# A change to a kernel

A Trainium2 kernel in Tile. Each change is traced through the code before it is run; then its result is given, and at the end why.

## The inputs

From the reference program:

~~~python
D_MODEL = 2048
BATCH = 1
SEQ = 256
DEPTH = 1
A_HEADS = 8
A_HEAD_DIM = 128
A_WIDTH = A_HEADS * A_HEAD_DIM
MOBA_BLOCK = 256
MOBA_TOPK = 3
MOBA_QBLOCK = 64
R_HEADS = 4
R_QK_DIM = 256
R_V_DIM = 512
R_QK_WIDTH = R_HEADS * R_QK_DIM
R_V_WIDTH = R_HEADS * R_V_DIM
R_CHUNK = 256
_FF_RAW = -(-8 * D_MODEL // 3)
D_FF = -(-_FF_RAW // 256) * 256
EPS = 1e-6
SEQ_ALIGN = 256
GLA_HEADS = 4
GLA_DK = 128
GLA_DV = 256
GLA_RANK = 16
GLA_TAU = 16.0
GLA_CHUNK = 64
DIFF_HEADS = 4
DIFF_DQK = 128
DIFF_DV = 2 * DIFF_DQK
Q_BLOCK = 128
D_FF_2 = 5632
CONV_W = 3
GLA_QK = GLA_HEADS * GLA_DK
GLA_V = GLA_HEADS * GLA_DV
DIFF_QK = DIFF_HEADS * 2 * DIFF_DQK
DIFF_V = DIFF_HEADS * DIFF_DV
MIX_WIDTH = GLA_V + DIFF_V
IN_SPLITS = (GLA_QK, GLA_QK, GLA_V, GLA_V, GLA_RANK, DIFF_QK, DIFF_QK, DIFF_V)
IN_COLS = sum(IN_SPLITS)
_drawn_inputs = setup_inputs
def setup_inputs(seed=0):
    out = dict(first_inputs(seed))
    for name, value in second_inputs(seed + 1).items():
        if name != "x":
            out[name + "_2"] = value
    return out
def setup_inputs(seed=0):
    import zlib
    import numpy as np
    out = dict(_drawn_inputs(seed))
    spreads = {}
    factors = {'q_norm': 8.0, 'k_norm': 8.0, 'b_alpha_2': 3.052, 'lambda_q1_2': 8.0, 'conv_b_2': 5.383}
    for name, (base, spread) in spreads.items():
        noise = np.random.default_rng([zlib.crc32(name.encode()), seed]).standard_normal(out[name].shape)
        drawn = base * np.exp(spread * noise) if base else spread * noise
        out[name] = __import__('jax').numpy.asarray(drawn.astype(out[name].dtype))
    for name, factor in factors.items():
        out[name] = (out[name] * factor).astype(out[name].dtype)
    return out
~~~

## The kernel

This version passes the check below. Parts that the changes do not touch are left out, as marked.

~~~python
import math
from collections import deque
from contextlib import ExitStack
import numpy as np
import concourse.bass as bass
import concourse.tile as tile
from concourse import bacc, mybir
from concourse.bass_utils import run_bass_kernel_spmd
F32 = mybir.dt.float32
F32R = mybir.dt.float32r
BF16 = mybir.dt.bfloat16
AF = mybir.ActivationFunctionType
ALU = mybir.AluOpType
AX = mybir.AxisListType
P = 128
S = 256
D = 2048
KT = D // P
EPS = 1e-6
FF = 5632
NG = FF // 512
PARTS = ((0, 6), (6, NG))
A_HEADS = 8
R_HEADS = 4
G_HEADS = 4
D_HEADS = 4
LEVELS = (1, 2, 4, 8, 16, 32, 64)
NEG = -1.0e30
SC128 = 128 ** -0.5
SLOTS = 15
LEAD_DMA = 6
LEAD_SPLIT = 3
RAW_BUFS = 4
PART_BUFS = 4
ACC_BUFS = 4
M_BUFS = 4
class Sched:
    def __init__(self, nc, wpool, blocks, room, roomy):
# ... lines 39 to 41 left out
        self.raw, self.parts = {}, {}
# ... lines 43 to 45 left out
        self.work = (deque(), deque())
        self.pre, self.post = [], []
        self.ended = deque()
    def later(self, n, fn):
        self.timed.append((self.now + n, fn))
    @staticmethod
    def cuts(block, n):
        return [slice(0, n)] if block else [slice(0, n // 2), slice(n // 2, n)]
    def load(self, upto):
        while self.n_dma <= min(upto, len(self.blocks) - 1):
            src = self.blocks[self.n_dma]
            n = src.shape[1]
            raw = self.wp.tile([P, 1024], F32, name="wraw", tag="wraw", bufs=RAW_BUFS)
# ... lines 59 to 64 left out
    def split(self, upto):
        nc = self.nc
        if self.hold is not None:
            upto = min(upto, self.hold)
        while self.n_split <= min(upto, len(self.blocks) - 1):
            self.load(self.n_split)
            n = self.blocks[self.n_split].shape[1]
            raw = self.raw.pop(self.n_split)
            if self.n_split in self.roomy:
                both = self.room([P, 2, 1024], F32R, name="wparts")
                hi, lo = both[:, 0], both[:, 1]
            else:
                hi = self.wp.tile([P, 1024], F32R, name="whi", tag="whi", bufs=PART_BUFS)
                lo = self.wp.tile([P, 1024], F32R, name="wlo", tag="wlo", bufs=PART_BUFS)
            for c in self.cuts(self.n_split, n):
                nc.scalar.activation(hi[:, c], raw[:, c], AF.Copy)
                nc.vector.tensor_tensor(lo[:, c], raw[:, c], hi[:, c].bitcast(F32), op=ALU.subtract)
                if self.n_split == 0:
                    self.between()
            self.parts[self.n_split] = (hi, lo)
            self.n_split += 1
    def advance(self, g):
        where = next(g, None)
        if where == "pre":
            self.pre.append(g)
        elif where == "post":
            self.post.append(g)
    def take(self, n=1):
        pre, self.pre = self.pre, []
# ... lines 94 to 98 left out
        post, self.post = self.post, []
# ... lines 100 to 104 left out
    def end(self, banks, cond, fn, *args):
        self.ended.append((banks, cond, fn, args))
    def drain(self, most=0):
        while self.ended:
            banks, cond, fn, args = self.ended[0]
            if not cond():
                if sum(e[0] for e in self.ended) <= most:
                    return
                if not self.step():
                    assert self.timed
                    self.run_timed()
                continue
            self.ended.popleft()
            g = fn(*args)
            if g is not None:
                self.advance(g)
    def run_timed(self):
        self.now += 1
        due = [f for n, f in self.timed if n <= self.now]
        self.timed = deque((n, f) for n, f in self.timed if n > self.now)
        for f in due:
            f()
    def tick(self):
        self.run_timed()
        self.step()
    def step(self):
        some = False
        for w in self.work:
            while w:
                try:
                    next(w[0])
                    some = True
                    break
                except StopIteration:
                    w.popleft()
        return some
    def flush(self):
        self.drain()
        while self.timed or self.pre or self.post:
            for g in [*self.pre, *self.post]:
                (self.pre if g in self.pre else self.post).remove(g)
                self.advance(g)
            self.run_timed()
def body(ctx, tc, A, out):
    nc = tc.nc
    cst = ctx.enter_context(tc.tile_pool(name="cst", bufs=1))
    big = ctx.enter_context(tc.tile_pool(name="big", bufs=SLOTS))
    wpool = ctx.enter_context(tc.tile_pool(name="wpool", bufs=1))
    tmp = ctx.enter_context(tc.tile_pool(name="tmp", bufs=1))
    ps = ctx.enter_context(tc.tile_pool(name="ps", bufs=1, space=bass.MemoryType.PSUM))
    ctx.enter_context(tc.manual_schedule())
    def slot(shape, dt=F32, name="slot"):
        return big.tile(shape, dt, name=name, tag="T8", bufs=SLOTS)
    def t256(name):
        return tmp.tile([P, S], F32, name=name, tag="u", bufs=6)
    def t384(name):
        return tmp.tile([P, 384], F32, name=name, tag="v", bufs=5)
    def t512(name):
        return tmp.tile([P, 512], F32, name=name, tag="w", bufs=7)
    def small(n, name, bufs=2):
        return tmp.tile([P, n], F32, name=name, tag=name, bufs=bufs)
    def mtile():
        return ps.tile([P, 512], F32, name="m", tag="m", bufs=M_BUFS)
    def acc_tile():
        return ps.tile([P, 512], F32, name="acc", tag="acc", bufs=ACC_BUFS)
    late = []
    def const(name, queue=None):
        src = A[name]
        t = cst.tile(list(src.shape), F32, name="c_" + name, tag="c_" + name)
        if queue is None:
            late.append((t, src))
        else:
            queue.dma_start(t, src)
        return t
    def copy(out, in_, scale=None):
        if scale is None:
            nc.scalar.activation(out, in_, AF.Copy)
        else:
            nc.scalar.activation(out, in_, AF.Identity, scale=scale)
    def tt(out, a, b, op):
        nc.vector.tensor_tensor(out, a, b, op=op)
    def ts(out, a, s, op):
        nc.vector.tensor_scalar(out, a, s, None, op0=op)
    def stt(out, a, s, b, op0, op1):
        nc.vector.scalar_tensor_tensor(out, a, s, b, op0=op0, op1=op1)
    def split(hi, lo, src, scale=None):
        copy(hi, src, scale)
        if scale is None:
            tt(lo, src, hi.bitcast(F32), ALU.subtract)
        else:
            stt(lo, src, scale, hi.bitcast(F32), ALU.mult, ALU.subtract)
    def halves(dst, src, scale=None):
        split(dst[:, 0], dst[:, 1], src, scale)
    def total(out, acc):
        t = tmp.tile([P, S], F32, name="t", tag="t", bufs=2)
        copy(t, acc[:, S:])
        tt(out, acc[:, :S], t, ALU.add)
    def pairs(ap, n=2):
        return ap.rearrange("p (a b) -> p a b", a=n)
    xin = [slot([P, 8, S], name="xin") for _ in range(2)]
    g_mix = const("norm_mix", nc.scalar)
    ident = const("ident")
    relm = const("relm")
    gains = {n: const(n) for n in ("norm_ffn", "attn_pre_norm_2", "ffn_pre_norm_2", "gla_norm_2", "diff_norm_2",
                                   "qk_norm", "lams", "conv_w_2", "conv_b_2")}
    ones = cst.tile([P, P], F32, name="ones")
    nc.vector.memset(ones, 1.0)
    warm = cst.tile([P, 1], F32, name="warm")
    nc.scalar.activation(warm, ones[:, 0:1], AF.Square)
    neghalf = cst.tile([P, 32], F32, name="neghalf")
    nc.vector.memset(neghalf, -0.5)
    junk = cst.tile([P, 512], BF16, name="junk")
    tasks = []
    def yes():
        return True
    def chunks(nk, per):
        return [list(range(k, min(k + per, nk))) for k in range(0, nk, per)]
    def T(arr, f, rhs, evac, when=yes):
        Ts([(arr, f)], rhs, [evac], when)
    def Ts(of, rhs, evacs, when=yes):
        ks = chunks(KT, 8)
        blks = [arr[f, :, c[0] * P:(c[-1] + 1) * P] for c in ks for arr, f in of]
        tasks.append(("T", blks, (ks, rhs, evacs, when)))
    def V(arr, g, lhs, evac, cs=range(KT // 2), when=yes, apart=()):
        blks = [arr[g, c].rearrange("p a b -> p (a b)") for c in cs]
        tasks.append(("V", blks, ([(2 * c, 2 * c + 1) for c in cs], lhs, evac, when, apart)))
    def W(arr, order, lhs, evac, evac_tile, hooks):
        order = list(order)
        blks = [arr[h, n] for h in range(2) for n in range(len(order) // 4)]
        tasks.append(("W", blks, (order, lhs, evac, evac_tile, hooks)))
    def C(fn):
        tasks.append(("C", [], fn))
    st = {}
    class Norm:
        def __init__(self, name, n, dim=D):
            self.name, self.n, self.dim = name, n, dim
            self.ready = False
            self.part = cst.tile([P, 2, n], F32, name="p_" + name)
            self.r = cst.tile([P, 2], F32, name="r_" + name)
        def feed(self, src, k, i, out=None):
            n = src.shape[-1]
            nc.scalar.activation(junk[:, :n] if out is None else out, src, AF.Square,
                                 accum_out=self.part[:, k, i:i + 1])
        def close(self, k=None):
            ms = small(2, "ms")
            if k is None:
                nc.vector.tensor_reduce(ms, self.part, axis=AX.X, op=ALU.add)
                root(self.r, ms, self.dim)
            else:
                nc.vector.tensor_reduce(ms[:, :1], self.part[:, k], axis=AX.X, op=ALU.add)
                root(self.r[:, k:k + 1], ms[:, :1], self.dim)
        def spread(self):
            m = bcast(self.r)
            self.bc = tmp.tile([P, S], F32, name="rbc", tag="rbc", bufs=1)
            copy(self.bc, m[:, :S])
            self.ready = True
    def root(out, ms, dim):
        nc.vector.tensor_scalar(ms, ms, 1.0 / dim, EPS, op0=ALU.mult, op1=ALU.add)
        nc.gpsimd.tensor_tensor(out, ms, neghalf[:, :ms.shape[-1]], op=ALU.pow)
    nx, n1, n2, nm, n3, nf = [Norm(n, c) for n, c in (("x", 1), ("x1", 4), ("x2", 4), ("m", 5), ("x3", 4), ("f", 5))]
    def bcast(col2):
        m = mtile()
        for k in range(2):
            nc.tensor.transpose(m[:, k * P:(k + 1) * P], col2[:, k:k + 1].to_broadcast([P, P]), ident)
        return m
    def new_h(key, n=4):
        st[key] = [None] * n
        st[("due", key)] = deque()
    def h_tile(key, f):
        if st[key][f // 4] is None:
            st[key][f // 4] = slot([P, 4, 2, S], F32R, name=key)
        return st[key][f // 4][:, f % 4]
    def make(key, f):
        due = st[("due", key)]
        while due and due[0][0] <= f:
            due.popleft()[1]()
    def step_of(key, f, fn, wait):
        entry = (f, fn)
        due = st[("due", key)]
        due.append(entry)
        def run():
            while any(e is entry for e in due):
                due.popleft()[1]()
        q.later(wait, run)
    def rhs_of(key, ahead=3):
        def rhs(k):
            make(key, k + ahead)
            return st[key][k // 4][:, k % 4]
        return rhs
    def turn(m, srcs, j, n=2):
        for i in range(n):
            for k, src in enumerate(srcs):
                nc.tensor.transpose(m[:, (i * len(srcs) + k) * P:][:, :P], src[:, (n * j + i) * P:][:, :P], ident)
    def turned(key, f0, srcs, use=None, then=None, gain=None, wait=2):
        def part(j):
            def fn():
                m = mtile()
                turn(m, srcs, j)
                f = f0 + 2 * j
                if use is not None:
                    use(f, m)
                    return
                h_tile(key, f)
                dst = st[key][f // 4][:, f % 4:f % 4 + 2]
                if gain is None:
                    split(dst[:, :, 0], dst[:, :, 1], pairs(m))
                else:
                    for i in range(2):
                        halves(dst[:, i], m[:, i * S:(i + 1) * S], gain(f + i))
            return fn
        for j in range(2):
            step_of(key, f0 + 2 * j, part(j), wait + j)
            if then is not None:
                step_of(key, f0 + 2 * j, lambda f=f0 + 2 * j: then(f), wait + j + 1)
    def cols(g, n=512):
        return slice(g * n, (g + 1) * n)
    hx1 = rhs_of("hx1")
    def alloc(key, shape, n=None, dt=F32):
        def fn():
            st[key] = slot(shape, dt, name=key) if n is None else [slot(shape, dt, name=key) for _ in range(n)]
        C(fn)
    st["qks"] = None
    def qk_evac(key, f, base):
        def evac(acc):
            y = st[key][:, f]
            total(y, acc)
            yield "post"
            sq = tmp.tile([P, S], F32, name="sq", tag="sq", bufs=2)
            nc.scalar.activation(sq, y, AF.Square)
            def stats():
                if st["qks"] is None:
                    st["qks"] = mtile()
                for k in range(2):
                    c = base + 2 * f + k
                    nc.tensor.matmul(st["qks"][:, c:c + 1], sq[:, k * P:(k + 1) * P], ones[:, 0:1],
                                     start=True, stop=True)
            q.later(1, stats)
        return evac
    def raw_evac(key, f):
        return lambda acc: total(st[key][:, f], acc)
    alloc("qa", [P, 8, S])
    alloc("ka", [P, 8, S])
    for f in range(8):
        T(A["w_qa"], f, hx1, qk_evac("qa", f, 0))
    for f in range(8):
        T(A["w_ka"], f, hx1, qk_evac("ka", f, 16))
    def attention():
        yield
        yield
        r = nx.r
        r2 = small(2, "r2")
        tt(r2, r, r, ALU.mult)
        f32t = small(32, "qkf", 1)
        ms = small(32, "qkm", 1)
        tt(pairs(ms, 16), pairs(st["qks"][:, :32], 16), r2[:, None, :].to_broadcast([P, 16, 2]), ALU.mult)
        root(f32t, ms, 128)
        gqk = small(1, "gqk", 1)
        stt(gqk, gains["qk_norm"][:, 0:1], SC128, gains["qk_norm"][:, 1:2], ALU.mult, ALU.mult)
        yield
        yield
        tt(pairs(f32t, 16), pairs(f32t, 16), r[:, None, :].to_broadcast([P, 16, 2]), ALU.mult)
        yield
        st["oa"] = [slot([P, 4, 2, S], F32R, name="oa") for _ in range(2)]
        for h in range(A_HEADS):
            m = bcast(f32t[:, 16 + 2 * h:18 + 2 * h])
            kh = t256("kh")
            stt(kh, st["ka"][:, h], gqk, m[:, :S], ALU.mult, ALU.mult)
            yield
            p, rs = yield from softmax_rows(st["qa"][:, h], kh, f32t[:, 2 * h:2 * h + 2], -(2.0 ** -(h + 1)))
            ts(p[:, :P], p[:, :P], rs[:, 0:1], ALU.mult)
            ts(p[:, P:], p[:, P:], rs[:, 1:2], ALU.mult)
            yield
            pt = transpose_rows(p)
            while ("va", h // 4) not in st:
                yield
            yield
            m = mtile()
            va = st["va"]
            nc.tensor.matmul(m[:, :S], va[:, 0, h * P:(h + 1) * P], pt[:, :S], start=True, stop=False)
            nc.tensor.matmul(m[:, P:S], va[:, 1, h * P:(h + 1) * P], pt[:, S:], start=False, stop=True)
            halves(st["oa"][h // 4][:, h % 4], m[:, :S])
            yield
    def softmax_rows(qT, kT, fq, slope):
        m = mtile()
        nc.tensor.matmul(m[:, :P], qT[:, :P], kT[:, :P], start=True, stop=True)
        nc.tensor.matmul(m[:, P:384], qT[:, P:], kT, start=True, stop=True)
        s = t384("s")
        copy(s[:, :P], m[:, :P], fq[:, 0:1])
        copy(s[:, P:], m[:, P:384], fq[:, 1:2])
        stt(s, relm, slope, s, ALU.mult, ALU.add)
        nmx = small(2, "nmx")
        nc.vector.tensor_reduce(nmx[:, 0:1], s[:, :P], axis=AX.X, op=ALU.max, negate=True)
        nc.vector.tensor_reduce(nmx[:, 1:2], s[:, P:], axis=AX.X, op=ALU.max, negate=True)
        yield
        sums = small(2, "sums", 4)
        nc.scalar.activation(s[:, :P], s[:, :P], AF.Exp, bias=nmx[:, 0:1], accum_out=sums[:, 0:1])
        nc.scalar.activation(s[:, P:], s[:, P:], AF.Exp, bias=nmx[:, 1:2], accum_out=sums[:, 1:2])
        rs = small(2, "rs", 4)
        nc.vector.reciprocal(rs, sums)
        return s, rs
    def transpose_rows(p):
        m = mtile()
        nc.tensor.transpose(m[:, :P], p[:, :P], ident)
        nc.tensor.transpose(m[:, P:S], p[:, P:S], ident)
        nc.tensor.transpose(m[:, S:384], p[:, S:384], ident)
        pt = t384("pt")
        copy(pt, m[:, :384])
        return pt
    C(lambda: q.work[0].append(attention()))
    alloc("va", [P, 2, 1024])
    def v_evac(key, g, norm):
        def evac(accs):
            for k in range(2):
                copy(st[key][:, k, cols(g)], accs[k], norm.r[:, k:k + 1])
            yield "pre"
            yield "pre"
            st[(key, g)] = True
        return evac
    for g in range(2):
        V(A["w_va"], g, hx1, v_evac("va", g, nx))
    alloc("qr", [P, 8, S])
    alloc("kr", [P, 8, S])
    for f in range(8):
        T(A["w_qr"], f, hx1, raw_evac("qr", f))
    for f in range(8):
        T(A["w_kr"], f, hx1, raw_evac("kr", f))
    def vr_evac(g):
        def evac(accs):
            if g % 2 == 0:
                st[f"vr{g // 2}"] = slot([P, 2, 2, 512], name="vr")
            dst = st[f"vr{g // 2}"][:, g % 2]
            for k in range(2):
                sm = small(1, "vsum", 4)
                nc.scalar.activation(dst[:, k], accs[k], AF.Identity, scale=nx.r[:, k:k + 1], accum_out=sm)
                mean = small(1, "vmean", 4)
                ts(mean, sm, 1.0 / 512, ALU.mult)
                ts(dst[:, k], dst[:, k], mean, ALU.subtract)
            yield "pre"
            yield "pre"
            st[("vr", g)] = True
        return evac
    zr = cst.tile([P, R_HEADS, 2], F32, name="zr")
# ... lines 447 to 488 left out
    def gr_evac(g):
        def evac(accs):
            sg = []
            for k in range(2):
                sg.append(t512("sg"))
                nc.scalar.activation(sg[k], accs[k], AF.Silu, scale=nx.r[:, k:k + 1])
            yield "pre"
            for k in range(2):
                stt(sg[k], st["z"][k][:, cols(g)], zr[:, g, k:k + 1], sg[k], ALU.mult, ALU.mult)
            turned("orr", 4 * g, sg, wait=1)
        return evac
# ... lines 500 to 502 left out
    def gate_evac(key, func, n):
        def evac(accs):
            st[key] = [t512("gate") for _ in range(2)]
            for k in range(2):
                nc.scalar.activation(st[key][k], accs[k], func, scale=n.r[:, k:k + 1])
        return evac
    def attn_out(accs):
        for k in range(2):
            tt(st["sa"][k], accs[k], st["sa"][k], ALU.mult)
    def ret_out(g):
        def evac(accs):
            sa, sr = st.pop("sa"), st.pop("sr")
            for k in range(2):
                tt(sr[k], accs[k], sr[k], ALU.mult)
                tt(sr[k], sr[k], sa[k], ALU.add)
            turned("mg", 4 * g, sr)
        return evac
# ... lines 520 to 525 left out
    def load_x1():
        st["x1"] = [slot([P, D], name="x1") for _ in range(2)]
        for k in range(2):
            nc.gpsimd.dma_start(st["x1"][k], A["x_rows"][k])
        new_h("hx2")
    def row_add(key, g, norm, gain):
        def evac(accs):
            xs = [st["x1"][k][:, cols(g)] for k in range(2)]
            for k in range(2):
                tt(xs[k], accs[k], xs[k], ALU.add)
            if norm is None:
                return
            yield "pre"
            for k in range(2):
                norm.feed(xs[k], k, g)
            turned(key, 4 * g, xs, gain=lambda f: gains[gain][:, f:f + 1], wait=1)
            if g == 3:
                q.later(1, norm.close)
        return evac
# ... lines 545 to 547 left out
    def ffn_u(j, n):
        def evac(accs):
            sg = st.pop("gate")
            for k in range(2):
                stt(sg[k], accs[k], n.r[:, k:k + 1], sg[k], ALU.mult, ALU.mult)
            turned("act", 4 * j, sg)
        return evac
    for a, b in PARTS:
        C(lambda n=b - a: new_h("act", n))
        for j in range(a, b):
            V(A["w_f1"], j, rhs_of("hx2"), gate_evac("gate", AF.Silu, n1))
            V(A["w_f1"], NG + j, rhs_of("hx2"), ffn_u(j - a, n1))
        if a:
            C(lambda: new_h("hx3"))
        for g in range(4):
            V(A["w_f1o"], g, lambda k, a=a: rhs_of("act")(k - 4 * a),
              row_add("hx3", g, n2 if a else None, "attn_pre_norm_2"), cs=range(2 * a, 2 * b))
    C(lambda: q.later(2, n2.spread))
    hx3 = rhs_of("hx3")
    def scaled_evac(key, f, n):
        def evac(acc):
            y = st[key][:, f]
            total(y, acc)
            tt(y, y, n.bc, ALU.mult)
        return evac
    def ga_evac(acc):
        g = t256("gaT")
        total(g, acc)
        tt(g, g, n2.bc, ALU.mult)
        nc.vector.memset(g[32:33, :], 1.0)
        st["gaT"] = g
        q.work[0].append(gla_scores())
    def gla_scores():
        lmr = slot([P, 12, P], name="lmr")
        nc.gpsimd.dma_start(lmr, A["lm"])
        mk = slot([P, 12, P], name="mk")
        nc.gpsimd.dma_start(mk[:, :8], A["mk"])
        up = mk[:, 8:].rearrange("p a b -> p (a b)")
        nc.gpsimd.dma_start(up, A["w_alpha_up_2"])
        yield
        lm = slot([P, 12, P], F32R, name="lm")
        copy(lm, lmr)
        la = slot([P, 2, 2, 512], F32R, name="la")
        z = [t512("z") for _ in range(2)]
        e = slot([P, 2, 512], name="e")
        for k in range(2):
            m = mtile()
            nc.tensor.matmul(m, st["gaT"][:, k * P:(k + 1) * P], up, start=True, stop=True)
            copy(z[k], m)
            nc.scalar.activation(e[:, k], m, AF.Abs)
            yield
        nc.scalar.activation(e, e, AF.Exp, scale=-1.0)
        yield
        yield
        nc.scalar.activation(e, e, AF.Ln, bias=ones[:, 0:1])
        yield
        yield
        for k in range(2):
            stt(z[k], z[k], 0.0, e[:, k], ALU.min, ALU.subtract)
            yield
            copy(la[:, 0, k], z[k])
            tt(la[:, 1, k], z[k], la[:, 0, k].bitcast(F32), ALU.subtract)
            yield
        st["sct"] = slot([P, G_HEADS, 384], name="sct")
        while "gqk_done" not in st:
            yield
        for h in range(G_HEADS):
            qT, kT = st["gqk"][:, h], st["gqk"][:, 4 + h]
            hs = slice(h * P, (h + 1) * P)
            E = slot([P, 8, S], name="E")
# ... lines 618 to 627 left out
            for lev in range(len(LEVELS) + 3):
                if lev == 0:
                    cur = (qT, kT)
                elif lev <= len(LEVELS):
                    ql, kl = t256("Ql"), t256("Kl")
                    nc.gpsimd.tensor_tensor(kl, E[:, lev - 1], kT, op=ALU.mult)
                    tt(ql, E[:, lev - 1], qT, ALU.mult)
                    cur = (ql, kl)
                elif lev == len(LEVELS) + 1:
                    ql = t256("Ql")
                    tt(ql[:, :P], E[:, 7, :P], kT[:, :P], ALU.mult)
                    tt(ql[:, P:], E[:, 7, P:], qT[:, P:], ALU.mult)
                    cur = (ql, None)
                if prev is not None:
                    m = mtile()
                    if prev[1] is None:
                        nc.tensor.matmul(m[:, :P], prev[0][:, :P], prev[0][:, P:], start=True, stop=True)
                        nc.scalar.activation(st["sct"][:, h, P:S], m[:, :P], AF.Copy, scale=SC128)
                    else:
                        for k in range(2):
                            ks = slice(k * P, (k + 1) * P)
                            nc.tensor.matmul(m[:, ks], prev[1][:, ks], prev[0][:, ks], start=True, stop=True)
                        mv = pairs(m[:, :S])
                        mask = mk[:, lev - 1][:, None, :].to_broadcast([P, 2, P])
                        dst = pairs(st["sct"][:, h, :], 3)[:, 0:3:2]
                        if lev == 1:
                            tt(dst, mv, mask, ALU.mult)
                        else:
                            x = pairs(t256("Ex"))
                            tt(x, mv, mask, ALU.mult)
                            tt(dst, dst, x, ALU.add)
                prev = cur
                yield
    alloc("gqk", [P, 8, S])
    Ts([(A["w_ga2"], 0), (A["w_gqk"], 0)], hx3, [ga_evac, scaled_evac("gqk", 0, n2)], when=lambda: n2.ready)
    for f in range(1, 8):
        T(A["w_gqk"], f, hx3, scaled_evac("gqk", f, n2))
    def gqk_done():
        st["gqk_done"] = True
    C(gqk_done)
    alloc("dq", [P, 8, S])
    for f in range(8):
        T(A["w_dq"], f, hx3, raw_evac("dq", f))
    alloc("dk", [P, 8, S])
    for f in range(8):
        T(A["w_dk"], f, hx3, scaled_evac("dk", f, n2))
    def diff():
        pr = small(2, "lamp", 1)
        tt(pr, gains["lams"][:, 0:2], gains["lams"][:, 2:4], ALU.mult)
        yield
        m = mtile()
        nc.tensor.matmul(m[:, :2], ones, pr, start=True, stop=True)
        le = small(2, "lame", 1)
        nc.scalar.activation(le, m[:, :2], AF.Exp)
        nlam = small(1, "nlam", 1)
        lam0 = 0.8 - 0.6 * math.exp(0.0)
        stt(nlam, le[:, 1:2], -lam0, le[:, 0:1], ALU.add, ALU.subtract)
        rsc = small(2, "rsc", 1)
        ts(rsc, n2.r, SC128, ALU.mult)
        dg = small(2, "dg", 1)
        ts(dg, gains["diff_norm_2"], 1.0 - lam0, ALU.mult)
        new_h("ob", 2)
        yield
        for h in range(D_HEADS):
            slope = -(2.0 ** (-8.0 * (h + 1) / D_HEADS))
            pp = []
            for c in range(2):
                pp.append((yield from softmax_rows(st["dq"][:, 2 * h + c], st["dk"][:, 2 * h + c], rsc, slope)))
                yield
            (p1, rs1), (p2, rs2) = pp
            ts(rs2, rs2, nlam, ALU.mult)
            for sl, k in ((slice(0, P), 0), (slice(P, 384), 1)):
                ts(p1[:, sl], p1[:, sl], rs1[:, k:k + 1], ALU.mult)
                stt(p1[:, sl], p2[:, sl], rs2[:, k:k + 1], p1[:, sl], ALU.mult, ALU.add)
            yield
            pt = transpose_rows(p1)
            yield
            while ("dv", h // 2) not in st:
                yield
            m = rows_of(pt, st["dv"], h)
            o = t512("o2")
            nc.vector.tensor_copy(o, m)
            rstd = small(2, "rstd")
            yield from row_stats(m, rstd)
            yield
            for k in range(2):
                copy(o[:, cols(k, S)], o[:, cols(k, S)], rstd[:, k:k + 1])
            yield
            m = mtile()
            turn(m, [o[:, :S], o[:, S:]], 0)
            for e in range(2):
                halves(h_tile("ob", 2 * h + e), m[:, cols(e, S)], dg[:, e:e + 1])
            yield
        st["ob_done"] = True
    def rows_of(pt, v, h):
        m = mtile()
        c = slice(h * S, (h + 1) * S)
        nc.tensor.matmul(m[:, :S], pt[:, :P], v[:, 0, c], start=True, stop=True)
        nc.tensor.matmul(m[:, S:], pt[:, P:S], v[:, 0, c], start=True, stop=False)
        nc.tensor.matmul(m[:, S:], pt[:, S:], v[:, 1, c], start=False, stop=True)
        return m
    def row_stats(m, out):
        ss = small(2, "ss")
        for k in range(2):
            nc.scalar.activation(junk[:, :S], m[:, cols(k, S)], AF.Square, accum_out=ss[:, k:k + 1])
        yield
        root(out, ss, 256)
    def gla_out():
        st["og"] = slot([P, 2, 1024], name="og")
        hr = small(2, "hr", 1)
        ts(hr, n2.r, 0.5, ALU.mult)
        st["hr"] = hr
        for h in range(G_HEADS):
            while ("gv", h // 2) not in st:
                yield
            m = rows_of(st["sct"][:, h], st["gv"], h)
            nc.vector.tensor_copy(st["og"][:, :, cols(h, S)], pairs(m))
            yield from row_stats(m, zr[:, h])
            yield
            tt(zr[:, h], zr[:, h], hr, ALU.mult)
            st[("og", h)] = True
            yield
    C(lambda: q.work[1].append(diff()))
    alloc("dv", [P, 2, 1024])
    for g in range(2):
        V(A["w_dv"], g, hx3, v_evac("dv", g, n2))
    alloc("gv", [P, 2, 1024])
    C(lambda: q.work[0].append(gla_out()))
    for g in range(2):
        V(A["w_gv"], g, hx3, v_evac("gv", g, n2))
    def gg_evac(g):
        def evac(accs):
            th = [t512("th") for _ in range(2)]
            for k in range(2):
                nc.scalar.activation(th[k], accs[k], AF.Tanh, scale=st["hr"][:, k:k + 1])
            yield "pre"
            for k in range(2):
                stt(th[k], th[k], 1.0, accs[k], ALU.add, ALU.mult)
                for i in range(2):
                    h = 2 * g + i
                    stt(th[k][:, cols(i, S)], th[k][:, cols(i, S)], zr[:, h, k:k + 1], st["og"][:, k, cols(h, S)],
                        ALU.mult, ALU.mult)
            turned("og_hl", 4 * g, th, gain=lambda f: gains["gla_norm_2"][:, f % 2:f % 2 + 1], wait=1)
        return evac
    C(lambda: new_h("og_hl", 2))
    for g in range(2):
        V(A["w_gg"], g, hx3, gg_evac(g), when=lambda g=g: ("og", 2 * g + 1) in st)
    def all_mixed():
        q.drain()
        while "ob_done" not in st:
            assert q.step()
        st["mm"] = [slot([P, D], name="mm") for _ in range(2)]
        st["post"] = slot([P, D], name="post")
        nc.gpsimd.dma_start(st["post"], A["attn_post_norm_2"])
        new_h("hx4")
    C(all_mixed)
    og_hl = rhs_of("og_hl")
    def mixed(k):
        return og_hl(k) if k < 8 else st["ob"][k // 4 - 2][:, k % 4]
    def mix_part(acc, k, i, c):
        nm.feed(acc, k, i)
        tt(st["mm"][k][:, c], acc, st["post"][:, c], ALU.mult)
    def wo2_evac(g):
        def evac(accs):
            for k in range(2):
                mix_part(accs[k], k, g, cols(g))
        return evac
    MIX = [*range(8, 16), *range(8)]
    for g in range(3):
        V(A["w_o_2"], g, mixed, wo2_evac(g), cs=[4, 5, 6, 7, 0, 1, 2, 3])
    def wo2_last(accs):
        for k in range(2):
            mix_part(accs[k][:, :S], k, 3, cols(6, S))
    def wo2_tile(k):
        def evac(acc):
            mix_part(acc[:, :S], k, 4, cols(7, S))
            nm.close(k)
        return evac
    def x4_row(k, g):
        x, y = [st[n][k][:, cols(g)] for n in ("x1", "mm")]
        stt(x, y, nm.r[:, k:k + 1], x, ALU.mult, ALU.add)
        n3.feed(x, k, g)
    def x4_turn(k, g):
        m = mtile()
        turn(m, [st["x1"][k][:, cols(g)]], 0, 4)
        for i in range(4):
            f = 4 * g + i
            halves(h_tile("hx4", f)[:, :, cols(k, P)], m[:, cols(i, P)], gains["ffn_pre_norm_2"][:, f:f + 1])
    def hooks(*fns):
        return [[(lambda f=f, a=a: f(*a)) for f, *a in row] for row in fns]
    W(A["w_o_2s"], MIX, mixed, wo2_last, wo2_tile, hooks(
        [(x4_row, 0, 0)], [(x4_row, 0, 1), (x4_turn, 0, 0)], [(x4_row, 0, 2), (x4_turn, 0, 1)],
        [(x4_row, 0, 3), (x4_turn, 0, 2)]))
    after = hooks([(x4_turn, 0, 3), (x4_row, 1, 0)], [(x4_row, 1, 1), (x4_turn, 1, 0)],
                  [(x4_row, 1, 2), (x4_turn, 1, 1)], [(x4_row, 1, 3), (x4_turn, 1, 2)],
                  [(x4_turn, 1, 3), (n3.close,)])
    cw, cb = gains["conv_w_2"], gains["conv_b_2"]
    def scaled(name, accs, n):
        y = [t512(name) for _ in range(2)]
        for k in range(2):
            copy(y[k], accs[k], n.r[:, k:k + 1])
        return y
    def conv(f0):
        def use(f, m):
            c = t512("cv")
            st[("cv", f)] = c
            f += f0
            for i in range(2):
                y, x = c[:, cols(i, S)], m[:, cols(i, S)]
                nc.scalar.activation(y, x, AF.Identity, scale=cw[:, 2, f + i:f + i + 1], bias=cb[:, f + i:f + i + 1])
                stt(y[:, 1:], x[:, :S - 1], cw[:, 1, f + i:f + i + 1], y[:, 1:], ALU.mult, ALU.add)
                stt(y[:, 2:], x[:, :S - 2], cw[:, 0, f + i:f + i + 1], y[:, 2:], ALU.mult, ALU.add)
        return use
    def gelu(f):
        c = st[("cv", f)]
        nc.scalar.activation(c, c, AF.Gelu_apprx_tanh)
    def gated(f, m):
        make("conv", f)
        c = st[("cv", f)]
        tt(c, m, c, ALU.mult)
    def act_split(f):
        h_tile("act", f)
        dst = st["act"][f // 4][:, f % 4:f % 4 + 2]
        split(dst[:, :, 0], dst[:, :, 1], pairs(st.pop(("cv", f))))
    def f2_evac(key, j, use, then):
        def evac(accs):
            turned(key, 4 * j, scaled("ab", accs, n3), use, then)
        return evac
    def f_out(g, part):
        def evac(accs):
            for k in range(2):
                y = st["ff"][k][:, cols(g)]
                if part == 0:
                    copy(y, accs[k])
                else:
                    out_sum(accs[k], k, g, cols(g))
            if part:
                yield "pre"
                for k in range(2):
                    out_gain(k, cols(g))
        return evac
    def out_sum(acc, k, i, c):
        y = st["ff"][k][:, c]
        tt(y, acc, y, ALU.add)
        nf.feed(y, k, i)
    def out_gain(k, c):
        y = st["ff"][k][:, c]
        tt(y, y, st["post"][:, c], ALU.mult)
    def f_last(accs):
        for k in range(2):
            out_sum(accs[k][:, :S], k, 3, cols(6, S))
        for k in range(2):
            out_gain(k, cols(6, S))
    def out_row(k, g):
        x, y = [st[n][k][:, cols(g)] for n in ("x1", "ff")]
        stt(y, y, nf.r[:, k:k + 1], x, ALU.mult, ALU.add)
        nc.sync.dma_start(out[k][:, cols(g)], y)
    def f_tile(k):
        def evac(acc):
            out_sum(acc[:, :S], k, 4, cols(7, S))
            nf.close(k)
            out_gain(k, cols(7, S))
            if k:
                for g in range(4):
                    out_row(k, g)
        return evac
    hx4 = lambda k: st["hx4"][k // 4][:, k % 4]
    def act_row(k):
        return st["act"][k // 4][:, k % 4]
    def start_ff():
        st["ff"] = [slot([P, D], name="ff") for _ in range(2)]
        st["post"] = slot([P, D], name="post")
        nc.gpsimd.dma_start(st["post"], A["ffn_post_norm_2"])
    for a, b in PARTS:
        C(lambda n=b - a: (new_h("act", n), new_h("conv", 0)))
# ... lines 903 to 917 left out
    def load_xin(n=1):
        for f in [next(loads) for _ in range(n)]:
            nc.sync.dma_start(xin[f // 8][:, f % 8:f % 8 + 2], A["x"][:, f:f + 2])
    def split_x(n):
        for f in [next(hxs) for _ in range(n)]:
            halves(h_tile("hx1", f), xin[f // 8][:, f % 8], g_mix[:, f:f + 1])
# ... lines 924 to 928 left out
    q.load(LEAD_DMA - 1)
    for i, (t, src) in enumerate(late):
        q.later(i + 2, lambda t=t, src=src: nc.sync.dma_start(t, src))
    q.between = lambda: split_x(4)
    q.split(0)
    split_x(2)
    q.split(1)
    split_x(6)
    def x_stats():
        xr = [slot([P, D], name="xr") for _ in range(2)]
        for k in range(2):
            nc.gpsimd.dma_start(xr[k], A["x_rows"][k])
            yield
        for k in range(2):
            yield
            yield
            nx.feed(xr[k], k, 0, out=xr[k])
        yield
        nx.close()
    q.work[0].append(x_stats())
    def row_products(accs, parts, ks, lhs, toks, n, first, last):
        hi, lo = parts
        for k in toks:
            for i, kk in enumerate(ks):
                x = lhs(kk)[:, :, k * P:(k + 1) * P]
                w = slice(i * n, (i + 1) * n)
                b, e = first and i == 0, last and i == len(ks) - 1
                nc.tensor.matmul(accs[k], x[:, 0], hi[:, w], start=b, stop=False)
                nc.tensor.matmul(accs[k], x[:, 1], hi[:, w], start=False, stop=False)
                nc.tensor.matmul(accs[k], x[:, 0], lo[:, w], start=False, stop=e)
    def by_tiles(ks, accs, lhs, n, first, last, hook, between=None):
        kept = []
        q.hold = q.pos + len(ks) - 1
        for t in range(2):
            for i, kk in enumerate(ks):
                if t == 0:
                    kept += q.take()
                row_products(accs, kept[i], kk, lhs, [t], n, first and i == 0, last and i == len(ks) - 1)
                if t:
                    q.hold += 1
# ... lines 969 to 977 left out
    for kind, blks, what in tasks:
# ... lines 979 to 1016 left out
        else:
# ... lines 1018 to 1027 left out
            ends = [evac_tile(k) for k in range(2)]
            by_tiles(quads, [r[:, :S] for r in rows], src, S, True, True,
                     lambda t, i: hook[i] if t else (), lambda t: ends[t](rows[t]))
    q.flush()
    assert not any(q.work) and not q.timed and not q.pre and not q.post
def _consts():
    i = np.arange(S)
    rel = i[:, None] - i[None, :]
    relm = np.where(rel >= 0, rel, -NEG).astype(np.float32)
    relm = np.concatenate([relm[:P, :P], relm[P:]], axis=1)
    decay = np.zeros((P, R_HEADS, 384), np.float32)
    for h in range(R_HEADS):
        lg = math.log(1.0 - 2.0 ** (-5.0 - h))
        d = np.where(rel >= 0, np.exp(lg * np.maximum(rel, 0)), 0.0) * 256 ** -0.5
        decay[:, h, :S] = d.T[:P]
        decay[:, h, S:] = d.T[P:, P:]
    t = np.arange(P)
    lm = np.zeros((P, 12, P), np.float32)
    mk = np.zeros((P, 8, P), np.float32)
    mk[:, 0] = np.eye(P) * SC128
    for n, L in enumerate(LEVELS):
        blk = t // L
        odd = blk % 2 == 1
        start, end = blk * L, blk * L + L - 1
        for c in range(P):
            if odd[c]:
                lm[start[c]:c + 1, n, c] = 1.0 / 16
            else:
                lm[c + 1:end[c] + 1, n, c] = 1.0 / 16
        mk[:, n + 1] = ((blk[None, :] == blk[:, None] + 1) & odd[None, :]) * SC128
    lm[:, 7] = (t[:, None] > t[None, :]) / 16.0
    lm[:, 8:11] = lm[:, 4:7]
    lm[:, 11] = (t[:, None] <= t[None, :]) / 16.0
    return {"ident": np.eye(P, dtype=np.float32), "relm": relm, "decay": decay, "lm": lm, "mk": mk}
def _tblk(w):
    k, f = w.shape
    return np.ascontiguousarray(w.reshape(k // P, P, f // P, P).transpose(2, 1, 0, 3).reshape(f // P, P, k))
def _vblk(w):
    k, f = w.shape
    return np.ascontiguousarray(w.reshape(k // (2 * P), 2, P, f // 512, 512).transpose(3, 0, 2, 1, 4))
def _wblk(w, order):
    k = w.shape[0] // P
    w = w[:, -512:].reshape(k, P, 2, 256)[list(order)]
    return np.ascontiguousarray(w.reshape(len(order) // 4, 4, P, 2, 256).transpose(3, 0, 2, 1, 4).reshape(2, -1, P, 1024))
def _cols(g):
    return np.ascontiguousarray(g.reshape(-1, P).T)
def _layout(a):
    r = _consts()
    r["x_rows"] = np.ascontiguousarray(a["x"][0].reshape(2, P, D))
    r["x"] = np.ascontiguousarray(a["x"][0].T.reshape(KT, P, S).transpose(1, 0, 2))
    w = a["w_in"][0]
# ... lines 1079 to 1095 left out
    up = np.zeros((P, 512), np.float32)
    up[:16] = a["w_alpha_up_2"][0]
    up[32] = a["b_alpha_2"][0]
# ... lines 1099 to 1112 left out
def kernel(**inputs):
    arrays = _layout({n: np.asarray(v) for n, v in inputs.items()})
    nc = bacc.Bacc("TRN2", target_bir_lowering=False, num_devices=1)
    aps = {n: nc.dram_tensor("in_" + n, v.shape, F32, kind="ExternalInput").ap() for n, v in arrays.items()}
    out = nc.dram_tensor("out", (2, P, D), F32, kind="ExternalOutput").ap()
    with tile.TileContext(nc) as tc, ExitStack() as ctx:
        body(ctx, tc, aps, out)
    r = run_bass_kernel_spmd(nc, [{"in_" + n: v for n, v in arrays.items()}], core_ids=[0])
    got = r.results[0]["out"]
    return np.ascontiguousarray(got.reshape(1, S, D))
~~~

## The check

Each version is built for the chip and then run in the instruction-level simulator with its race detector on. The run must end, and the outputs must be finite and agree with the reference within bounds. A version can fail by a data race, a semaphore race, a deadlock, NaN or inf, wrong values, a read of memory that it has not written, or a refusal by the build. The simulator fills memory that was never written with NaN and refuses most reads of bytes that still belong to an earlier tile. Tile gives a tile its slot at its first write; tiles of one tag take their slots in the order in which the code first writes them, while other ready work may be reordered; a deadlock over slots is found when the kernel is built. The race detector takes semaphore waits and drains, with what follows from them, as order. Queue order serves between TensorE's matmuls and transposes, except in the row-tile case below; on another engine it does not order a compute instruction's write after an earlier compute instruction's read, whatever the distance. It also counts as data races, when nothing orders them, two engines on one PSUM bank and 32-partition quadrant, reads included; two matmuls from different row tiles of one tiling mode into one bank and quadrant; and two Pool instructions in which different Q7 cores both read or both write the same 16 partitions, the cores being counted from each operand's start partition. A wait on an engine's compute instruction covers its earlier compute instructions. Most reads of SBUF or PSUM bytes last written under another tensor's name are refused, padding included.

## Change 1, to the kernel above

~~~diff
--- before.py
+++ after.py
@@ -195,6 +195,11 @@
             stt(lo, src, scale, hi.bitcast(F32), ALU.mult, ALU.subtract)
     def halves(dst, src, scale=None):
         split(dst[:, 0], dst[:, 1], src, scale)
+    def highs_lows(parts):
+        for dst, src, scale in parts:
+            copy(dst[:, 0], src, scale)
+        for dst, src, scale in parts:
+            stt(dst[:, 1], src, scale, dst[:, 0].bitcast(F32), ALU.mult, ALU.subtract)
     def total(out, acc):
         t = tmp.tile([P, S], F32, name="t", tag="t", bufs=2)
         copy(t, acc[:, S:])
@@ -309,8 +314,7 @@
                 if gain is None:
                     split(dst[:, :, 0], dst[:, :, 1], pairs(m))
                 else:
-                    for i in range(2):
-                        halves(dst[:, i], m[:, i * S:(i + 1) * S], gain(f + i))
+                    highs_lows([(dst[:, i], m[:, cols(i, S)], gain(f + i)) for i in range(2)])
             return fn
         for j in range(2):
             step_of(key, f0 + 2 * j, part(j), wait + j)
@@ -342,6 +346,17 @@
         return evac
     def raw_evac(key, f):
         return lambda acc: total(st[key][:, f], acc)
+    def v_evac(key, g, norm):
+        def evac(accs):
+            for k in range(2):
+                copy(st[key][:, k, cols(g)], accs[k], norm.r[:, k:k + 1])
+            yield "pre"
+            yield "pre"
+            st[(key, g)] = True
+        return evac
+    alloc("va", [P, 2, 1024])
+    for g in range(2):
+        V(A["w_va"], g, hx1, v_evac("va", g, nx), when=lambda: nx.ready)
     alloc("qa", [P, 8, S])
     alloc("ka", [P, 8, S])
     for f in range(8):
@@ -411,17 +426,6 @@
         copy(pt, m[:, :384])
         return pt
     C(lambda: q.work[0].append(attention()))
-    alloc("va", [P, 2, 1024])
-    def v_evac(key, g, norm):
-        def evac(accs):
-            for k in range(2):
-                copy(st[key][:, k, cols(g)], accs[k], norm.r[:, k:k + 1])
-            yield "pre"
-            yield "pre"
-            st[(key, g)] = True
-        return evac
-    for g in range(2):
-        V(A["w_va"], g, hx1, v_evac("va", g, nx))
     alloc("qr", [P, 8, S])
     alloc("kr", [P, 8, S])
     for f in range(8):
@@ -562,7 +566,7 @@
         for g in range(4):
             V(A["w_f1o"], g, lambda k, a=a: rhs_of("act")(k - 4 * a),
               row_add("hx3", g, n2 if a else None, "attn_pre_norm_2"), cs=range(2 * a, 2 * b))
-    C(lambda: q.later(2, n2.spread))
+    C(lambda: q.later(4, n2.spread))
     hx3 = rhs_of("hx3")
     def scaled_evac(key, f, n):
         def evac(acc):
@@ -658,19 +662,16 @@
                             tt(dst, dst, x, ALU.add)
                 prev = cur
                 yield
+    alloc("dv", [P, 2, 1024])
+    for g in range(2):
+        V(A["w_dv"], g, hx3, v_evac("dv", g, n2))
+    T(A["w_ga2"], 0, hx3, ga_evac)
     alloc("gqk", [P, 8, S])
-    Ts([(A["w_ga2"], 0), (A["w_gqk"], 0)], hx3, [ga_evac, scaled_evac("gqk", 0, n2)], when=lambda: n2.ready)
-    for f in range(1, 8):
+    for f in range(8):
         T(A["w_gqk"], f, hx3, scaled_evac("gqk", f, n2))
     def gqk_done():
         st["gqk_done"] = True
     C(gqk_done)
-    alloc("dq", [P, 8, S])
-    for f in range(8):
-        T(A["w_dq"], f, hx3, raw_evac("dq", f))
-    alloc("dk", [P, 8, S])
-    for f in range(8):
-        T(A["w_dk"], f, hx3, scaled_evac("dk", f, n2))
     def diff():
         pr = small(2, "lamp", 1)
         tt(pr, gains["lams"][:, 0:2], gains["lams"][:, 2:4], ALU.mult)
@@ -690,9 +691,11 @@
         yield
         for h in range(D_HEADS):
             slope = -(2.0 ** (-8.0 * (h + 1) / D_HEADS))
+            while ("dqk", h) not in st:
+                yield
             pp = []
             for c in range(2):
-                pp.append((yield from softmax_rows(st["dq"][:, 2 * h + c], st["dk"][:, 2 * h + c], rsc, slope)))
+                pp.append((yield from softmax_rows(*[st["dqk"][h // 2][:, 4 * (h % 2) + i + c] for i in (0, 2)], rsc, slope)))
                 yield
             (p1, rs1), (p2, rs2) = pp
             ts(rs2, rs2, nlam, ALU.mult)
@@ -715,8 +718,7 @@
             yield
             m = mtile()
             turn(m, [o[:, :S], o[:, S:]], 0)
-            for e in range(2):
-                halves(h_tile("ob", 2 * h + e), m[:, cols(e, S)], dg[:, e:e + 1])
+            highs_lows([(h_tile("ob", 2 * h + e), m[:, cols(e, S)], dg[:, e:e + 1]) for e in range(2)])
             yield
         st["ob_done"] = True
     def rows_of(pt, v, h):
@@ -747,14 +749,26 @@
             tt(zr[:, h], zr[:, h], hr, ALU.mult)
             st[("og", h)] = True
             yield
+    def dqk_evac(h, i):
+        def evac(acc):
+            if h % 2 == 0 and i == 0:
+                st.setdefault("dqk", []).append(slot([P, 8, S], name="dqk"))
+            y = st["dqk"][h // 2][:, 4 * (h % 2) + i]
+            total(y, acc)
+            if i >= 2:
+                tt(y, y, n2.bc, ALU.mult)
+            if i == 3:
+                yield "post"
+                st[("dqk", h)] = True
+        return evac
     C(lambda: q.work[1].append(diff()))
-    alloc("dv", [P, 2, 1024])
-    for g in range(2):
-        V(A["w_dv"], g, hx3, v_evac("dv", g, n2))
+    for h in range(D_HEADS):
+        for i in range(4):
+            T(A["w_dk" if i >= 2 else "w_dq"], 2 * h + i % 2, hx3, dqk_evac(h, i))
     alloc("gv", [P, 2, 1024])
-    C(lambda: q.work[0].append(gla_out()))
     for g in range(2):
         V(A["w_gv"], g, hx3, v_evac("gv", g, n2))
+    C(lambda: q.work[0].append(gla_out()))
     def gg_evac(g):
         def evac(accs):
             th = [t512("th") for _ in range(2)]
@@ -775,7 +789,7 @@
     def all_mixed():
         q.drain()
         while "ob_done" not in st:
-            assert q.step()
+            assert q.step() or "ob_done" in st
         st["mm"] = [slot([P, D], name="mm") for _ in range(2)]
         st["post"] = slot([P, D], name="post")
         nc.gpsimd.dma_start(st["post"], A["attn_post_norm_2"])
@@ -810,9 +824,8 @@
     def x4_turn(k, g):
         m = mtile()
         turn(m, [st["x1"][k][:, cols(g)]], 0, 4)
-        for i in range(4):
-            f = 4 * g + i
-            halves(h_tile("hx4", f)[:, :, cols(k, P)], m[:, cols(i, P)], gains["ffn_pre_norm_2"][:, f:f + 1])
+        highs_lows([(h_tile("hx4", f)[:, :, cols(k, P)], m[:, cols(f - 4 * g, P)],
+                     gains["ffn_pre_norm_2"][:, f:f + 1]) for f in range(4 * g, 4 * g + 4)])
     def hooks(*fns):
         return [[(lambda f=f, a=a: f(*a)) for f, *a in row] for row in fns]
     W(A["w_o_2s"], MIX, mixed, wo2_last, wo2_tile, hooks(
@@ -833,8 +846,10 @@
             st[("cv", f)] = c
             f += f0
             for i in range(2):
+                nc.scalar.activation(c[:, cols(i, S)], m[:, cols(i, S)], AF.Identity,
+                                     scale=cw[:, 2, f + i:f + i + 1], bias=cb[:, f + i:f + i + 1])
+            for i in range(2):
                 y, x = c[:, cols(i, S)], m[:, cols(i, S)]
-                nc.scalar.activation(y, x, AF.Identity, scale=cw[:, 2, f + i:f + i + 1], bias=cb[:, f + i:f + i + 1])
                 stt(y[:, 1:], x[:, :S - 1], cw[:, 1, f + i:f + i + 1], y[:, 1:], ALU.mult, ALU.add)
                 stt(y[:, 2:], x[:, :S - 2], cw[:, 0, f + i:f + i + 1], y[:, 2:], ALU.mult, ALU.add)
         return use
@@ -945,6 +960,7 @@
             nx.feed(xr[k], k, 0, out=xr[k])
         yield
         nx.close()
+        nx.ready = True
     q.work[0].append(x_stats())
     def row_products(accs, parts, ks, lhs, toks, n, first, last):
         hi, lo = parts
~~~

### Trace

1. The hunks, in order.
- `highs_lows` is added: all high copies first, then all low subtractions, on the same PSUM source.
- `turned` with a gain now uses it.
- `v_evac` and the two `w_va` tasks move to the front with `when=lambda: nx.ready`. The old copies are removed.
- `n2.spread` moves from `later(2)` to `later(4)`.
- `dv` and its V tasks move ahead of `w_ga2`. `Ts` with `when=n2.ready` becomes a plain `T`. `gqk` runs f = 0..7. The `dq` and `dk` tasks go.
- `diff` waits on `("dqk", h)` and reads `st["dqk"]`. Its split uses `highs_lows`.
- `dqk_evac` is added with 16 tasks and two T8 slots. `gla_out` is queued after the `gv` tasks.
- The `all_mixed` assertion is loosened. `x4_turn` uses `highs_lows`. `conv` does both ACT writes first. `nx.ready = True` is added.

2. `highs_lows` in `turned`: `dst[:, i]` is [P, 2, 256] and `cols(i, S)` is i*256..i*256+255, the old range. ACT writes `dst[:, 0]`. VectorE reads it with PSUM as its only PSUM tensor, since the scale is a [P,1] pointer. The two engines on one bank are separated by Tile, which the Trainium skill does not say for this order; the language's bank-level dependencies cover it. In `diff`, `h_tile("ob", 2h+e)` gives the same slices as before. Values are unchanged.

3. `x4_turn`: f runs 4g..4g+3, so `cols(f - 4 * g, P)` is 0..3 times 128, as before. `conv`: y at i=0 is columns 0..255 of `c`, and the taps at columns 1 and 2 read x from 0. Both ACT writes precede the taps in code. Same values.

4. Does the early `va` meet an unset `nx.r`? `drain` holds the evacuation until `nx.ready`. `x_stats` has 2 + 4 + 1 = 7 yields, so the eighth `next` sets the flag and ends by StopIteration, for which `step` may return False. Then `assert self.timed` is needed. The 11 late constants are queued at ticks 2..12, past the eighth, so `timed` is not empty. Two V tasks hold 2 + 2 of 4 acc banks. This closes.

5. First task is now V: block 0 is [P, 1024], cut in two halves, with `split_x(4)` after each, then 2 and 6: 16 k-tiles. Eight blocks cover k pairs 0..15. Fine.

6. Are `n2.r` and `n2.bc` written before use? `row_add` for g=3 resumes on a `pre`, then queues `close` one tick later. `spread` comes at four. The first `dv` evacuation follows 8 blocks, and `ga_evac` follows 18. The call sites of `tick` are left out. With a tick per block both are written in time.

7. `dqk_evac` indices: head h, i in 0..3, row `4 * (h % 2) + i`; i = 0,1 is q and 2,3 is k. `diff` reads `i + c` for i in (0, 2): q row c, k row 2+c. Tasks use `2 * h + i % 2`, the right output block. k rows get `n2.bc`, q rows get `rsc`. The list holds tile 0 at h=0 and tile 1 at h=2. Correct.

8. Do the T8 slots suffice? The pool has `SLOTS = 15`, one slot per tile. Live while `gla_scores` is inside its head loop:
- `x1` 2 (residual later), `hx3` 4 (read by `w_gg`): 6.
- `mk`, `lm`, `la`, `sct`, `E`, `gqk`: 12. `lmr` and `e` are dead; each head's `E` follows the last one's readers. `lm` and `la` are presumably read in the omitted lines making `E`.
- `dv`: 13. It is now written before `gqk` and is read until the last `diff` head.
- `dqk` tile 0: 14. Tile 1: 15.
- `ob` tile 0: 16.

9. Does the old order reach 16? Count blocks after `gqk_done`. `dq` and `dk` take 32 and the first `dv` evacuation is near 40, giving at most 6 + 6 + 3 = 15. Its `ob` write needs `("dv", 0)` near 42 and a few more steps, near 46 to 49. `gla_scores` needs at least 4 * 10 = 40 steps plus omitted yields, so it can be over by then. The old count fits.

10. The new order by the same clock. T tasks have 2 blocks each. `("dqk", 0)` is set after 4 tasks, block 8, plus one `post`: about 9. `dqk` tile 1 is first written at the ninth task's end, about 18. Head 0 of `diff` then takes: two softmax pieces of two steps each (4), combine (5), transpose (6), `rows_of` and stats (7), root (8), scale (9), turn and `ob` (10). `dv` is already done, so nothing delays it. `ob` tile 0 is first written near 19 or 20.

11. Where is `gla_scores` near block 20? Each head yields 10 times at least, so with one step of each queue per `tick` it is in its second or third head. All of `mk`, `lm`, `la`, `sct`, `gqk` and `E` have reads later in code. The `ob` write is an ACT instruction that waits for a sixteenth slot. The releases need `gla_scores` instructions, ACT ones among them, issued behind it. Freeing any slot needs later code: `dv` needs later `diff` heads, `dqk` needs heads 1 and 3. The next `E` would wait likewise. That is a cycle.

12. Can the omitted lines change this? The block loop sets the step rate. With two steps per block, `gla_scores` ends at 20 or later while `dqk` tile 1 comes at 18 and `ob` near 14, still 16. Only about three steps per block would clear it. The first `gv` write near 40 would be behind that point.

13. Remaining places. `all_mixed` tolerates a final step that returns False. `gla_out` queued after `gv` finds `gv` set after two `pre` turns within the 8 blocks of `w_gg`. `rs` and `sums` have 4 buffers for two live softmaxes. PSUM tags are unchanged.

14. Weighing: values and indices hold. The one exposed place is the T8 pool, where `dv` and `ob` tile 0 now overlap the earlier heads of `gla_scores` and the count goes to 16. The forecast is a slot deadlock found at build, less than certain because the step rate is in omitted lines.

Verdict before the run: it deadlocks (chance of passing: 39 in 100).

### Result

The version deadlocked.

~~~text
DeadlockException: Deadlock detected!
Tile ob_13186 (needed by I-13187, InstActivation from kernel.py::183) is waiting for a slot of tag 'T8' of pool 'big' (bufs=15); all of that tag's slots are held by E_12987, dqk_12590, dqk_13167, dv_11735, gqk_12118, hx3_11147, hx3_11352, hx3_11557, hx3_11763, la_12144, lm_12142, mk_12115, sct_12409, x1_5914, x1_5915.
Tile wraw_13234 (needed by I-13235, InstDMACopy from kernel.py::60) is waiting for a slot of tag 'wraw' (without tag= or offset=, a tile's tag is its name) of pool 'wpool' (bufs=4); all of that tag's slots are held by wraw_13074, wraw_13111, wraw_13145, wraw_13192.
If the tiles on a line above must be live at the same time, raise bufs= for their tag or give some of them another tag.
  line 1134, in kernel: with tile.TileContext(nc) as tc, ExitStack() as ctx:
~~~

## Trying a fix

Steps 8 to 11 found it: `ob_13186` is the sixteenth tile against `bufs=15`, and `mk`, `lm`, `la`, `gqk`, `E_12987` await later `gla_scores` code. The first `ob` write must follow that code. The first `gv` write, near block 40, may have the same exposure and is given the same wait.

~~~diff
--- before.py
+++ after.py
@@ -663,4 +663,5 @@
                 prev = cur
                 yield
+        st["scored"] = True
     alloc("dv", [P, 2, 1024])
     for g in range(2):
@@ -706,5 +707,5 @@
             pt = transpose_rows(p1)
             yield
-            while ("dv", h // 2) not in st:
+            while "scored" not in st or ("dv", h // 2) not in st:
                 yield
             m = rows_of(pt, st["dv"], h)
@@ -768,5 +769,5 @@
     alloc("gv", [P, 2, 1024])
     for g in range(2):
-        V(A["w_gv"], g, hx3, v_evac("gv", g, n2))
+        V(A["w_gv"], g, hx3, v_evac("gv", g, n2), when=lambda: "scored" in st)
     C(lambda: q.work[0].append(gla_out()))
     def gg_evac(g):
~~~

With both waits, `mk`, `lm`, `la`, `gqk` and the last `E` have all their readers in code before `ob` or `gv` is written. At the first `og_hl` tile there are at most `x1` 2, `hx3` 4, `sct`, `gv`, `og`, `dv`, `dqk` 2, `ob` 2 and itself, 15. `drain` can step `gla_scores` to its end, and the waiting `diff` keeps `step` true. The risk lies in left-out loop lines and the later `diff` heads. Chance of passing: 77 in 100.

The patched version passed the check.

The run confirms that the patched version gets its slots; it was not run on a chip. It cures the fault. The wait stands before `rows_of` of head 0, so the rest of that head and all of heads 1 to 3 of `diff`, not only the `ob` writes, give up their overlap with the head loop of `gla_scores`. "The first `ob` write must follow that code" is too strong: moving `mk` out of T8 would also free one slot of the tag. The `gv` wait, resting on a step rate guessed from left-out lines, was not tested alone.

## Why change 1 failed

Tile gives a tile its slot at its first write, and a tile of a full tag waits until the last access of a holder, read or write, has finished. The build deadlocks when no holder can finish without that first write, because the remaining accesses of each wait for it in turn, over an engine's order or over another tile. A reader that only stands behind the write in code is no fault if it can still run first. The message names the holders, but it does not print the chain of waits behind each. Before the change, `diff` could not reach its first `ob` write until `("dv", 0)` was set, and the `dv` tasks came after all `dq` and `dk` tasks.

On a chip. The build stops while the instructions are being ordered, so no program exists and nothing reaches a chip.

The trace in hindsight. The forecast was right. Steps 8 to 11 decided it. One detail of step 5 is false: eight blocks cover k pairs 0..7, which are k-tiles 0..15, not "k pairs 0..15"; nothing later rests on it. Step 9 is weak: "at least 4 * 10 = 40 steps" is a lower bound, so it cannot show that the old `gla_scores` ends in time; only the passing run shows that the old order fits. Steps 6, 9, 10, 11 and 12 assume a step rate set in omitted lines, and step 8 guesses at the omitted readers of `lm` and `la`. The result settles which tiles are held at the first `ob` write; the patched version's pass agrees that holding that write back until `gla_scores` has ended is enough, together with the `gv` wait.

To carry over. When a change moves a long-lived tile earlier or lets a background generator start sooner, list every live tile of the shared tag at the moment of each new first write, including those of the other generators, and compare the count with `bufs`. Where the count is higher, ask whether some holder can end without the new tile; it is a deadlock only if none can.
